# A change to a kernel

A Trainium2 kernel in raw Bass. Each change is traced through the code before it is run; then its result is given, and at the end why.

## The inputs

From the reference program:

~~~python
D_MODEL = 1024
BATCH = 1
SEQ = 512
DEPTH = 1
DEC_BATCH = 8
DEC_SEQ = 1
PAST_LEN = 4096
PAGE_SIZE = 128
W_CONF = D_MODEL // 2
CONF_K = 31
POOL_WINDOWS = (2, 4, 8, 16)
N_POOL_GROUPS = 4
W_POOL = D_MODEL // 2
POOL_GW = W_POOL // N_POOL_GROUPS
POOL_OUT_GW = D_MODEL // N_POOL_GROUPS
POOL_BUF = 15
W_SC = D_MODEL // 2
SC_K = 3
N_BRANCH = 3
SPLIT_SIZES = (W_CONF, W_CONF, W_POOL, W_SC, W_SC, W_SC, D_MODEL, D_MODEL, D_MODEL)
D_IN = 2 * W_CONF + W_POOL + 3 * W_SC + N_BRANCH * D_MODEL
N_GROUPS = 4
EXP_PER_GROUP = 4
N_EXPERTS = N_GROUPS * EXP_PER_GROUP
TOP_K_INNER = 2
D_FF_EXPERT = D_MODEL // 2
EPS = 1e-6
kernel_name = "hybrid_conv_pool_shortconv_hmoe_step"
~~~

The reference program's inputs, by name, type and shape:

~~~text
x_prompt: float32 [1, 512, 1024]
x_sample: float32 [8, 1, 1024]
state_conf: float32 [1, 8, 30, 512]
state_pool: float32 [1, 8, 15, 512]
state_sconv: float32 [1, 8, 2, 512]
c_prompt: float32 [1, 1024]
c_sample: float32 [8, 1024]
w_ada: float32 [1, 1024, 6144]
b_ada: float32 [1, 6144]
norm1_g: float32 [1, 1024]
norm2_g: float32 [1, 1024]
final_g: float32 [1024]
w_in: float32 [1, 1024, 6144]
conf_dw: float32 [1, 31, 512]
conf_dw_b: float32 [1, 512]
conf_ln_g: float32 [1, 512]
conf_ln_b: float32 [1, 512]
conf_pw: float32 [1, 512, 1024]
pool_w: float32 [1, 4, 128, 256]
pool_scale: float32 [1, 1024]
sc_dw: float32 [1, 3, 512]
sc_out: float32 [1, 512, 1024]
w_o: float32 [1, 1024, 1024]
router_g: float32 [1, 1024, 4]
router_g_b: float32 [1, 4]
router_e: float32 [1, 1024, 16]
router_e_b: float32 [1, 16]
exp_w1: float32 [1, 16, 1024, 512]
exp_w3: float32 [1, 16, 1024, 512]
exp_w2: float32 [1, 16, 512, 1024]
~~~

## The kernel

This version passes the check below. Parts that the changes do not touch are left out, as marked.

~~~python
from contextlib import ExitStack
import numpy as np
import concourse.bass as bass
from concourse import mybir
ALU = mybir.AluOpType
ACT = mybir.ActivationFunctionType
AX = mybir.AxisListType
F32 = mybir.dt.float32
F32R = mybir.dt.float32r
BF16 = mybir.dt.bfloat16
I32 = mybir.dt.int32
P = 128
D = 1024
KD = D // P
# ... lines 15 to 18 left out
NTILE = NP // P + 1
# ... lines 20 to 36 left out
SPLIT = 4
QUARTER = 1024
TURN = 12
N_IN = 4 * G_ADA
N_MIX = N_IN + 4 * G_IN
N_WO = N_MIX + 9
# ... lines 43 to 48 stand in the diff
Q_TURN = Q_SCALE + 2
AHEAD = 4
R_TAPS, R_STAPS, R_CB, R_LG, R_LB, R_N1, R_PS = 0, 31, 34, 35, 36, 37, 39
N_PARAM = 41
def trunk_step(nc, x_prompt, x_sample, state_conf, state_pool, state_sconv, c_prompt, c_sample, w_ada,
               b_ada, norm1_g, norm2_g, final_g, w_in, conf_dw, conf_dw_b, conf_ln_g, conf_ln_b, conf_pw,
               pool_w, pool_scale, sc_dw, sc_out, w_o, router_g, router_g_b, router_e, router_e_b, exp_w1,
# ... lines 56 to 62 stand in the diff
        def sb(name, shape, dt=F32):
            return ctx.enter_context(nc.sbuf_tensor(name, shape, dt))
        def sem(name):
            return ctx.enter_context(nc.semaphore(name))
        raw = sb("raw", [P, RAW, QUARTER])
        w_hi = sb("w_hi", [P, SPLIT, QUARTER], F32R)
        w_lo = sb("w_lo", [P, SPLIT, QUARTER], F32R)
        hT_hi = sb("hT_hi", [P, KD, NT], F32R)
        hT_lo = sb("hT_lo", [P, KD, NT], F32R)
        region_a = sb("region_a", [P, 3 * KD * NT])
        region_b = sb("region_b", [P, 13500])
        pT = sb("pT", [P, KW, N_PARAM])
        confT = sb("confT", [P, KW, ND, CK - 1])
        poolT = sb("poolT", [P, KW, ND, PB])
        sconvT = sb("sconvT", [P, KW, ND, SK - 1])
        cT_hi = sb("cT_hi", [P, KD, 16], F32R)
        cT_lo = sb("cT_lo", [P, KD, 16], F32R)
        scaleT = sb("scaleT", [P, KD, ND + 1])
        shiftT = sb("shiftT", [P, KD, ND + 1])
        ident = sb("ident", [P, P])
        onesK = sb("onesK", [P, P])
        before = sb("before", [P, P], BF16)
        ones16 = sb("ones16", [P, P], BF16)
        sums = sb("sums", [P, 4, 2 * NTILE])
        wrouter = sb("wrouter", [P, KD, NR])
        rbias = sb("rbias", [P, NR])
        small = sb("small", [P, 128])
        onehot_both = sb("onehot_both", [P, NTILE, NE], BF16)
        tok_id = sb("tok_id", [P, NTILE], I32)
        tile_no = sb("tile_no", [P, MAX_TILES], I32)
# ... lines 93 to 99 stand in the diff
            v = region[:, at:at + n]
            if len(dims) == 2:
                return v.rearrange("p (a b) -> p a b", b=dims[1])
            if len(dims) == 3:
                return v.rearrange("p (a b c) -> p a b c", b=dims[1], c=dims[2])
            return v
        def slot(ring, s, k):
            return ring[:, s, :].rearrange("p (k n) -> p k n", k=k)
        def raw_place(n, turn=None):
            if n < N_EXP:
                count, step = n // RAW + 1, TURN // RAW
                place = raw[:, n % RAW, :]
                ready = raw_ready[n % RAW]
            else:
                c = n - N_EXP
                if c % TURN < RAW:
                    s = (N_EXP + c % TURN) % RAW
                    place, ready = raw[:, s, :], raw_ready[s]
                    count = (N_EXP - s + RAW - 1) // RAW + c // TURN + 1
                else:
                    place, ready = more_raw[c % TURN - RAW], more_ready[c % TURN - RAW]
                    count = c // TURN + 1
                step = 1
            return place, ready, 16 * count if turn is None else turn * (16 * step) + 16 * count
        def split_slot(n):
            return (n - (N_WO - N_MIX) * (n >= N_WO)) % SPLIT
        def splits(n):
            return n + 1 - (N_WO - N_MIX) * (n >= N_WO)
        x_in = carve(region_a, 0, NTILE, D)
        conf_raw = carve(region_a, 5120, 2, W)
        pool_raw = carve(region_a, 6144, W)
        sconv_raw = carve(region_a, 6656, W)
        c_raw = carve(region_a, 7168, D)
        square_junk = carve(region_a, 8192, D)
        params = carve(region_a, 9216, W)[0:N_PARAM]
        zeros = square_junk
        gates = carve(region_a, 0, 3 * KD, NT)
        x1 = carve(region_a, 0, NTILE, D)
        bvec = carve(region_a, 5120, 5, D)
        G2, FG, G1, SH2, SC2 = range(5)
        sc2_dec = carve(region_a, 10240, D)
        n2b = carve(region_a, 11264, D)
        more_raw = [region_a[:, at:at + QUARTER] for at in range(7168, 12288, QUARTER)]
        mod = region_b[0:ND + 1, 0:6 * D]
        UA, UB, UC = CK - 1 + NT, PB + NT, SK - 1 + NT
        ua = carve(region_b, 0, KW, UA)
        va = carve(region_b, 2200, KW, NT)
        ub = carve(region_b, 4280, KW, UB)
        pooled = carve(region_b, 6420, KW, NT)
        uc = carve(region_b, 8500, KW, UC)
        sbr = carve(region_b, 10588, KW, NT)
        squares = carve(region_b, 0, KW, NT)
        rstdT = carve(region_b, 4280, NT)
        tail = carve(region_b, 8500, 3, W)[0:40]
        h2 = carve(region_b, 0, 2, D)
        h2T = carve(region_b, 2048, KD, P)
        t_row = carve(region_b, 3072, D)
        sq_row = carve(region_b, 4096, D)
        xg = carve(region_b, 5120, D)
        silu_t = carve(region_b, 7168, FF)
        act_t = carve(region_b, 7680, FF)
        y_t = carve(region_b, 8192, D)
        g1_dec = carve(region_b, 9216, D)
        sh2_dec = carve(region_b, 10240, D)
        g2_dec = carve(region_b, 11264, D)
        yg = [carve(region_b, at, 2, D) for at in (9216, 0, 5120, 7168)]
        more_raw.append(carve(region_b, 2048, QUARTER))
        xgT_hi, xgT_lo = (t[:, :, 0:P] for t in (hT_hi, hT_lo))
        actT_hi, actT_lo = (t[:, 0:KF, P:2 * P] for t in (hT_hi, hT_lo))
        tmp_a = sb("tmp_a", [P, UB])
        tmp_b = sb("tmp_b", [P, UB])
        sig = pooled[:, 2:4, :]
        rcount = sb("rcount", [P, 16])
# ... lines 173 to 178 left out
        const_ready = sem("const_ready")
        sums_ready = sem("sums_ready")
        conv_step = sem("conv_step")
        pool_chain = sem("pool_chain")
# ... lines 183 to 186 left out
        more_ready = [sem(f"more_ready{s}") for s in range(TURN - RAW)]
        hi_done = sem("hi_done")
        lo_done = sem("lo_done")
# ... lines 190 to 228 left out
        h2_ready = sem("h2_ready")
        h2_stored = [sem(f"h2_stored{i}") for i in range(2)]
        h2T_done = sem("h2T_done")
        h2T_ready = sem("h2T_ready")
        logit_done = sem("logit_done")
        logits_ready = sem("logits_ready")
        diff_ready = sem("diff_ready")
        exp_ready = sem("exp_ready")
# ... lines 237 to 246 stand in the diff
        silu_ready = sem("silu_ready")
        act_ready = sem("act_ready")
        actT_done = sem("actT_done")
        y_act = sem("y_act")
        y_dve = sem("y_dve")
# ... lines 252 to 256 left out
        share_ready = sem("share_ready")
# ... lines 258 to 260 left out
        dve_step = sem("dve_step")
        act_step = sem("act_step")
        route_at = [12288]
        def routing(*dims):
            route_at[0] += int(np.prod(dims))
            return carve(region_b, route_at[0] - int(np.prod(dims)), *dims)
        logits = routing(NTILE, NR)
        rank4 = routing(4)
        valid = routing(NTILE)
        gdiff, eq4, tmp4, gone, sel, one_a, one_b, exp_g = (routing(NTILE, 4) for _ in range(8))
        col1 = routing(NTILE, 6)
        work16 = routing(NTILE, NE)
        slotbase = routing(NTILE, NE)
        share = routing(2, NTILE)
        slot_f = routing(2, NTILE)
# ... lines 276 to 281 stand in the diff
        def rows(i):
            return P if i < NP // P else ND
        def halves(m):
            return ps[:, 2 * m:2 * m + 2, 0:HT]
        def split(ap):
# ... lines 287 to 304 left out
        def _(sp):
# ... lines 306 to 308 left out
            sp.dma_start(c_raw[0:ND, :], c_sample).then_inc(ld_c, 16)
            sp.dma_start(c_raw[ND:ND + 1, :], c_prompt).then_inc(ld_c, 16)
            def load(n, k, src):
                place, ready, _ = raw_place(n)
                sp.dma_start(place.rearrange("p (k n) -> p k n", k=k), src).then_inc(ready, 16)
            def column_group(view, first_n, i):
                for q in range(TURN):
                    sp.wait_ge(hi_done, TURN * i + (first_n + q - RAW + 1))
                    sp.wait_ge(lo_done, TURN * i + (first_n + q - RAW + 1))
                    g, k = q // 4, 2 * (q % 4)
                    load(first_n + q, 2, view[:, k:k + 2, bass.ds(i * (3 * COLS) + g * COLS, COLS)])
            for n in range(TURN):
                if n == RAW:
                    sp.dma_start(mod, b_ada[0].partition_broadcast(ND + 1)).then_inc(ld_mod, 16)
                    for dst, src in row_loads:
                        sp.dma_start(dst, src).then_inc(ld_rows, 16)
                    for i in range(NP // P):
                        sp.dma_start(x_in[:, i, :], x_prompt[0, i * P:(i + 1) * P, :]).then_inc(ld_x, 16)
                    sp.dma_start(x_in[0:ND, 4, :], x_sample.rearrange("b t d -> (b t) d")).then_inc(ld_x, 16)
                if n >= RAW:
                    sp.wait_ge(hi_done, n - RAW + 1)
                    sp.wait_ge(lo_done, n - RAW + 1)
                k = 2 * (n % 4)
                load(n, 2, ada_v[:, k:k + 2, n // 4 * COLS:(n // 4 + 1) * COLS])
            with sp.Fori(1, G_ADA // 3) as i:
                column_group(ada_v, 0, i)
            with sp.Fori(0, G_IN // 3) as i:
                column_group(in_v, N_IN, i)
            def free(n):
                if N_MIX <= n - RAW < N_WO:
                    sp.wait_ge(mix_done, 11 if n - RAW == N_MIX else 12 + 2 * (n - RAW - N_MIX))
                else:
                    sp.wait_ge(hi_done, splits(n - RAW))
                    sp.wait_ge(lo_done, splits(n - RAW))
# ... lines 343 to 348 left out
                    load(n, KW, w[0].rearrange("(k p) n -> p k n", p=P)[:, :, q * 256:(q + 1) * 256])
            for h in range(2):
                for q in range(4):
                    n = N_WO + 4 * h + q
                    free(n)
# ... lines 354 to 361 stand in the diff
                    sp.wait_ge(logits_ready, NTILE)
                    sp.wait_ge(h2T_ready, NTILE)
            def up_weights(c, wx, e, j):
                for q in range(4):
                    turn_free(c + q, j)
                    load(N_EXP + c + q, 2, wx[0, bass.ds(e, 1), 2 * q * P:(2 * q + 2) * P, :].rearrange("a (k p) n -> p (a k) n", p=P))
            def down_weights(c, e, j):
                for q in range(KF):
                    turn_free(c + q, j)
                    load(N_EXP + c + q, 1, exp_w2[0, bass.ds(e, 1), q * P:(q + 1) * P, :].rearrange("a p n -> p a n"))
            def expert_of(at):
                return sp.value_load(table[0:1, at], min_val=0, max_val=NE - 1)
            up_weights(0, exp_w1, 0, None)
            up_weights(4, exp_w3, 0, None)
            sp.wait_ge(table_ready, 4)
            last = sp.value_load(table[0:1, MAX_TILES + 1:MAX_TILES + 2], min_val=NE - 1, max_val=MAX_TILES - 1)
            up_weights(8, exp_w1, expert_of(slice(2, 3)), None)
            with sp.Fori(1, last) as j:
                up_weights(0, exp_w3, expert_of(bass.ds(j + 1, 1)), j)
                down_weights(4, expert_of(bass.ds(j, 1)), j)
                up_weights(8, exp_w1, expert_of(bass.ds(j + 2, 1)), j)
            up_weights(0, exp_w3, expert_of(bass.ds(last + 1, 1)), last)
            down_weights(4, expert_of(bass.ds(last, 1)), last)
            down_weights(8, expert_of(bass.ds(last + 1, 1)), last)
        @block.tensor
        def _(pe):
# ... lines 388 to 393 left out
            pe.wait_ge(const_ready, 2)
# ... lines 395 to 399 left out
            for n in range(N_IN):
                g, q = n // 4, n % 4
                pe.wait_ge(lo_done, n + 1)
                if q == 0 and g >= 3:
                    pe.wait_ge(mod_ready, g - 2)
                hi, lo = split_weights(n, 2)
                for k in range(2):
                    x = (cT_hi[:, 2 * q + k, :], cT_lo[:, 2 * q + k, :])
                    m = three(ps[0:16, 5 + g % 3, :], x, (hi[:, k, :], lo[:, k, :]), q == 0 and k == 0, q == 3 and k == 1)
# ... lines 409 to 439 left out
            with pe.Fori(0, G_IN // 3) as i:
                for n in range(TURN):
                    g, q = n // 4, n % 4
                    pe.wait_ge(lo_done, TURN * i + splits(N_IN + n))
                    hi, lo = split_weights(N_IN + n, 2)
                    for m in range(4):
# ... lines 446 to 450 left out
                        for k in range(2):
                            kk = 2 * q + k
                            first, final = kk == 0, kk == KD - 1
                            for w, x, start, stop in ((hi, hT_hi, first, False), (hi, hT_lo, False, False), (lo, hT_hi, False, final)):
# ... lines 455 to 501 left out
            def w_o_part(out, i, kk, w, k):
                n = rows(i)
                hi, lo = w
                x = (hT_hi[:, kk, i * P:i * P + n], hT_lo[:, kk, i * P:i * P + n])
                return three(out, x, (hi[:, k, :], lo[:, k, :]), kk == 0, kk == KD - 1)
            for q in range(4):
                pe.wait_ge(lo_done, splits(N_WO + q))
                for k in range(2):
# ... lines 510 to 513 left out
                    for i in range(NTILE):
                        mm = w_o_part(ps[0:rows(i), i, :], i, 2 * q + k, split_weights(N_WO + q, 2), k)
                mm.then_inc(quarter_used, 1)
            def w_o_tile(i):
                if i >= 2:
                    pe.wait_ge(t_ready, i - 1)
                for q in range(4):
                    pe.wait_ge(lo_done, splits(N_WO + 4 + q))
                    for k in range(2):
                        mm = w_o_part(ps[0:rows(i), 5 + i % 2, :], i, 2 * q + k, split_weights(N_WO + 4 + q, 2), k)
# ... lines 524 to 527 left out
            def router_tile(i):
                n = rows(i)
# ... lines 530 to 549 left out
                    pe.matmul(ps[:, 7, i * NE:(i + 1) * NE], (before if j == i else ones16)[:, :], oh[:, j, :], start=(j == 0), stop=(j == i))
            for j in range(NTILE):
                mm = pe.matmul(ps[:, 7, NTILE * NE:(NTILE + 1) * NE], ones16[:, :], oh[:, j, :], start=(j == 0), stop=(j == NTILE - 1))
            mm.then_inc(count_done, 1)
            def turn_rows(j):
                pe.wait_ge(xg_ready, 16 * j + 16)
# ... lines 556 to 561 stand in the diff
                    pe.wait_ge(lo_done, TURN * j + splits(n))
                    hi, lo = split_weights(n, 2)
                    for k in range(2):
                        kk = 2 * q + k
                        mm = three(ps[:, bank, :], (xgT_hi[:, kk, :], xgT_lo[:, kk, :]), (hi[:, k, :], lo[:, k, :]), kk == 0, kk == KD - 1)
                    mm.then_inc(quarter_used, 1)
            def down(c, j):
                for q in range(KF):
                    n = N_EXP + c + q
                    pe.wait_ge(lo_done, TURN * j + splits(n))
                    x = (actT_hi[:, q, :], actT_lo[:, q, :])
                    for h in range(2):
                        hs = slice(h * COLS, (h + 1) * COLS)
                        mm = three(ps[:, 4 + h, :], x, (w_hi[:, split_slot(n), hs], w_lo[:, split_slot(n), hs]), q == 0, q == KF - 1)
                    mm.then_inc(quarter_used, 1)
            def turn_product(j):
                pe.wait_ge(act_ready, j + 1)
# ... lines 579 to 591 stand in the diff
            pe.wait_ge(silu_ready, 1)
            up(8, 0, 0)
            def w3_of(j):
                pe.wait_ge(act_ready, j)
                up(0, j, 1)
            def w2_of(c, turn, jn, y_before):
                pe.wait_ge(actT_lo_done, jn)
                pe.wait_ge(y_act, y_before)
                pe.wait_ge(y_dve, y_before)
# ... lines 601 to 606 stand in the diff
                pe.wait_ge(xgT_lo_done, j + 2)
                pe.wait_ge(silu_ready, j + 1)
                up(8, j, 0)
            w3_of(last)
            w2_of(4, last, last, before_last)
            turn_product(last)
            w2_of(8, last, last + 1, last)
        @block.scalar
        def _(act):
            steps = [0]
            def link(ins):
                steps[0] += 1
                ins.then_inc(act_step, 1)
                act.wait_ge(act_step, steps[0])
            def hi(n, turn=None):
                place, ready, count = raw_place(n, turn)
                act.wait_ge(ready, count)
                if splits(n) > SPLIT or turn is not None:
                    act.wait_ge(quarter_used, splits(n) - SPLIT if turn is None else turn * TURN + (splits(n) - SPLIT))
                act.activation(w_hi[:, split_slot(n), :], place, ACT.Copy).then_inc(hi_done, 1)
# ... lines 627 to 630 left out
            for n in range(N_IN):
                hi(n)
                if Q_NORM <= n < Q_NORM + NTILE:
# ... lines 634 to 639 left out
                    act.activation(square_junk[0:rows(i), :], x_in[0:rows(i), i, :], ACT.Square, accum_out=sums[0:rows(i), 0, i:i + 1]).then_inc(ssq_ready, 1)
# ... lines 641 to 650 left out
            for q in range(7):
                hi(N_IN + q)
# ... lines 653 to 663 left out
            for g in range(G_IN):
                if g == 9:
                    act.wait_ge(y_zeroed, 16 * (MAX_TILES - NE))
# ... lines 667 to 684 left out
                for q in range(4 * g + 7, min(4 * g + 11, 4 * G_IN)):
                    hi(N_IN + q)
# ... lines 687 to 707 left out
            for q in range(2):
                hi(N_WO + q)
            for j in range(KD):
                act.wait_ge(merged, KD + j + 1)
                act.activation(hT_hi[:, j, :], gates[:, KD + j, :], ACT.Copy).then_inc(m_hi_done, 1)
                if j in (3, 5):
                    hi(N_WO + 2 + j // 5)
# ... lines 715 to 719 left out
            act.dma_start(bvec[:, FG, :], final_g.partition_broadcast(P)).then_inc(ld_bcast, 16)
            act.wait_ge(out_stored, 16 * 9)
            for n, dst in enumerate((g1_dec, sh2_dec, sc2_dec, g2_dec)):
                act.dma_start(dst[0:ND, :], mod_dram[0:ND, n * D:(n + 1) * D]).then_inc(ld_dec, 16)
            for i in range(NP // P):
                act.dma_start(x1[:, i, :], x_prompt[0, i * P:(i + 1) * P, :]).then_inc(ld_x, 16)
# ... lines 726 to 737 stand in the diff
                if i >= 1:
                    act.wait_ge(logit_done, i)
                for half, bank in ((0, i), (1, 7)):
# ... lines 741 to 746 stand in the diff
            def silu_tile(j):
                act.wait_ge(quarter_used, TURN * j + splits(N_EXP - 1))
                act.wait_ge(act_ready, j)
                act.activation(silu_t, ps[:, 0, :], ACT.Silu).then_inc(silu_ready, 1)
            def turned_rows_out(j):
                act.wait_ge(xgT_done, j + 1)
# ... lines 753 to 756 left out
                act.activation(y_t[:, 0:COLS], ps[:, 4, :], ACT.Copy).then_inc(y_act, 1)
            def y_store(jn, jm):
                act.wait_ge(y_act, jn)
                act.wait_ge(y_dve, jn)
                act.dma_start(y_dram[bass.ds(jm * P, P), :], y_t).then_inc(y_stored, 16)
# ... lines 762 to 771 stand in the diff
            turned_rows_out(0)
            his(4, 8)
            act.wait_ge(quarter_used, splits(N_EXP + 3))
            act.activation(silu_t, ps[:, 0, :], ACT.Silu).then_inc(silu_ready, 1)
            his(8, 11)
            turned_rows_out(1)
            turned_product_out(0)
            his(11, 15)
            with act.Fori(1, last) as j:
                his(3, 4, j)
                silu_tile(j)
                his(4, 8, j)
                turned_rows_out(j + 1)
                his(8, 11, j)
                y_out(j - 1, TURN * j + splits(N_EXP + 7))
                turned_product_out(j)
                his(11, 12, j)
                y_store(j, j - 1)
                his(12, 15, j)
            his(3, 4, last)
            silu_tile(last)
            his(4, 11, last)
            y_out(before_last, TURN * last + splits(N_EXP + 7))
            y_store(last, before_last)
            turned_product_out(last)
            his(11, 12, last)
            y_out(last, TURN * last + splits(N_EXP + 11))
            y_store(last + 1, last)
            act.wait_ge(share_ready, 1)
            def scale_first(i):
                n = rows(i)
                act.wait_ge(yg_ready[i % 4][0], 16 * (i // 4 + 1))
                act.activation(yg[i % 4][0:n, 0, :], yg[i % 4][0:n, 0, :], ACT.Copy, scale=share[0:n, 0, i:i + 1]).then_inc(yg_scaled, 1)
            scale_first(0)
            for i in range(NTILE):
                n = rows(i)
# ... lines 808 to 817 left out
        @block.gpsimd
        def _(pool):
            pool.memset(ident[:, :], 0.0).then_inc(pool_chain, 1)
            pool.memset(before[:, :], 1.0).then_inc(pool_chain, 1)
            pool.memset(onesK[:, :], 1.0 / W).then_inc(pool_chain, 1)
# ... lines 823 to 829 stand in the diff
            pool.affine_select(out=before[:, :], in_=before[:, :], compare_op=ALU.is_gt, fill=0.0, base=0,
                               pattern=[[1, P]], channel_multiplier=-1).then_inc(const_ready, 1)
            pool.wait_ge(set_free[0], 1)
            pool.memset(zeros, 0.0).then_inc(pool_chain, 1)
# ... lines 834 to 862 stand in the diff
            pool.sem_inc(gather_free, 1)
            for i in range(NTILE):
                n = rows(i)
                if i >= 4:
                    pool.wait_ge(x2_ready, 1)
                for k in range(2):
                    pool.indirect_dma_start(yg[i % 4][0:n, k, :], None, y_dram, bass.IndirectOffsetOnAxis(ap=slot_i[0:n, k, i:i + 1], axis=0)).then_inc(yg_ready[i % 4][k], 16)
                if i >= 3:
                    for t in ((0,) if i == 3 else range(1, NTILE)):
                        pool.wait_ge(moe_ready, t + 1)
                        pool.tensor_tensor(x1[0:rows(t), t, :], x1[0:rows(t), t, :], yg[t % 4][0:rows(t), 1, :], ALU.add).then_inc(x2_ready, 1)
        @block.vector
        def _(dve):
            steps = [0]
            def link(ins, signal=None, value=0):
                if signal is None:
                    steps[0] += 1
                ins.then_inc(dve_step if signal is None else signal, 1)
                dve.wait_ge(dve_step if signal is None else signal, steps[0] if signal is None else value)
            def rsqrt(ms, root, out, tmp, n_root):
                dve.wait_ge(root_ready, n_root)
                link(dve.reciprocal(out, root))
# ... lines 885 to 891 left out
            def rest(out, whole, first):
                return dve.tensor_tensor(out, whole, first.bitcast(F32), ALU.subtract)
            def lo(n, turn=None):
                count = splits(n) if turn is None else turn * TURN + splits(n)
                dve.wait_ge(hi_done, count)
                rest(w_lo[:, split_slot(n), :], raw_place(n)[0], w_hi[:, split_slot(n), :]).then_inc(lo_done, 1)
# ... lines 898 to 919 left out
            def scale_out():
# ... lines 921 to 923 left out
                for h in range(2):
                    s = dve.tensor_tensor(scaleT[:, 4 * h:4 * h + 4, :], scaleT[:, 4 * h:4 * h + 4, :],
                                          pT[:, :, R_N1 + h:R_N1 + h + 1].broadcast_to([P, KW, ND + 1]), ALU.mult)
# ... lines 927 to 945 left out
            for n in range(N_IN + 4):
                lo(n)
# ... lines 948 to 959 left out
                elif 3 <= i < 6:
                    for t in range(2 * i - 6, min(2 * i - 4, NTILE)):
                        dve.tensor_scalar(x_in[0:rows(t), t, :], x_in[0:rows(t), t, :], sums[0:rows(t), 3, t:t + 1], None, ALU.mult).then_inc(xn_ready, 1)
# ... lines 963 to 977 left out
            for q in range(4, 7):
                lo(N_IN + q)
# ... lines 980 to 992 left out
            def conv_sampled():
                prod = confT[:, :, :, :]
                for c in range(KW):
                    s = dve.tensor_tensor(prod[:, c, :, :], confT[:, c, :, :], pT[:, c:c + 1, 0:CK - 1].broadcast_to([P, ND, CK - 1]), ALU.mult)
# ... lines 997 to 999 left out
                link(dve.tensor_reduce(va_d, prod, AX.X, ALU.add))
                link(dve.tensor_tensor(dec, ua_d, pT[:, :, CK - 1:CK].broadcast_to([P, KW, ND]), ALU.mult))
                link(dve.tensor_tensor(va_d, va_d, dec, ALU.add))
                dve.tensor_tensor(va_d, va_d, pT[:, :, R_CB:R_CB + 1].broadcast_to([P, KW, ND]), ALU.add).then_inc(conv_ready, 1)
            def pooling(g):
# ... lines 1005 to 1016 left out
                link(dve.tensor_reduce(tot, poolT[:, g, :, PB - (w - 1):PB], AX.X, ALU.add))
# ... lines 1018 to 1037 left out
            for q in range(7, 4 * G_IN):
# ... lines 1039 to 1042 left out
                lo(N_IN + q)
# ... lines 1044 to 1074 left out
            for base, first in ((12, 2 * KD), (20, 0)):
                if base == 20:
                    lo(N_WO)
                    lo(N_WO + 1)
                for j in range(KD):
                    s = unit(base + j)
                    tmp = (tmp_a, tmp_b)[j % 2][:, 0:NT]
                    link(dve.tensor_tensor(split(tmp), halves(s), split(gates[:, first + j, :]), ALU.mult), set_free[s], free_at(base + j))
                    dve.tensor_tensor(gates[:, KD + j, :], gates[:, KD + j, :], tmp, ALU.add).then_inc(merged, 1)
                    if base == 20 and j:
                        merged_rest(j - 1)
                        if j in (4, 6):
                            lo(N_WO + j // 2)
# ... lines 1088 to 1091 left out
            dve.memset(valid[:, 0:NTILE - 1], 1.0)
            link(dve.memset(valid[:, NTILE - 1:NTILE], 0.0))
            dve.memset(valid[0:ND, NTILE - 1:NTILE], 1.0)
            link(dve.memset(logits[:, :, :], 0.0))
            for q in range(4, 8):
                lo(N_WO + q)
            dve.wait_ge(ld_bcast, 16 * 6)
            dve.wait_ge(ld_dec, 16 * 4)
            link(dve.scalar_tensor_tensor(bvec[:, SC2, :], bvec[:, SC2, :], 1.0, n2b, ALU.add, ALU.mult))
# ... lines 1101 to 1106 stand in the diff
                link(dve.tensor_scalar(sums[0:n, 1, col:col + 1], sums[0:n, 0, col:col + 1], 1.0 / D, EPS, ALU.mult, ALU.add), ms_ready, n_root)
                rsqrt(sums[0:n, 1, col:col + 1], sums[0:n, 2, col:col + 1], sums[0:n, 3, col:col + 1], sums[0:n, 2, col:col + 1], n_root)
                return sums[0:n, 3, col:col + 1]
            def logit_tile(i):
                n = rows(i)
                dve.wait_ge(logit_done, i + 1)
                dve.tensor_tensor(logits[0:n, i, :], ps[0:n, i, 0:NR], rbias[0:n, :], ALU.add).then_inc(logits_ready, 1)
            for i in range(NTILE):
                n = rows(i)
# ... lines 1116 to 1118 left out
                else:
                    dve.wait_ge(quarter_used, splits(N_WO + 7))
# ... lines 1121 to 1125 left out
                if i >= 2:
                    dve.wait_ge(h2T_done, i - 1)
                    dve.wait_ge(h2_stored[i % 2], 16 * (i // 2))
                sc2 = bvec[0:n, SC2, :] if prompt else sc2_dec[0:ND, :]
                link(dve.scalar_tensor_tensor(h2[0:n, i % 2, :], x1[0:n, i, :], r, sc2, ALU.mult, ALU.mult))
                shift = bvec[0:n, SH2, :] if prompt else sh2_dec[0:ND, :]
# ... lines 1132 to 1139 stand in the diff
                link(dve.tensor_reduce(col1[:, :, 0], rank_tmp, AX.X, ALU.max))
                link(dve.tensor_tensor(out, rank_tmp, col1[:, :, 0:1].broadcast_to(T5), ALU.is_equal))
            glog, elog = logits[:, :, 0:NG], logits[:, :, NG:NR]
            link(dve.tensor_reduce(col1[:, :, 0], glog, AX.X, ALU.max))
            link(dve.tensor_tensor(gdiff, glog, col1[:, :, 0:1].broadcast_to(T5), ALU.subtract), diff_ready, 1)
            link(dve.tensor_scalar(eq4, gdiff, 0.0, None, ALU.is_equal))
            first_of(eq4, tmp4, gone)
            link(dve.tensor_tensor(gone, gone, valid[:, :, None].broadcast_to(T5), ALU.mult))
            e44 = elog.rearrange("p t (g j) -> p t g j", g=NG)
            w44 = work16.rearrange("p t (g j) -> p t g j", g=NG)
            link(dve.tensor_tensor(w44, e44, gone[:, :, :, None].broadcast_to([P, NTILE, NG, EG]), ALU.mult))
            link(dve.tensor_reduce(sel, work16.rearrange("p t (g j) -> p t j g", g=NG), AX.X, ALU.add))
            link(dve.tensor_reduce(col1[:, :, 1], sel, AX.X, ALU.max))
            link(dve.tensor_tensor(sel, sel, col1[:, :, 1:2].broadcast_to(T5), ALU.subtract))
            link(dve.tensor_scalar(eq4, sel, 0.0, None, ALU.is_equal))
            first_of(eq4, tmp4, one_a)
            link(dve.scalar_tensor_tensor(sel, one_a, -1.0e30, sel, ALU.mult, ALU.add))
            link(dve.tensor_reduce(col1[:, :, 2], sel, AX.X, ALU.max), diff_ready, 2)
            link(dve.tensor_tensor(eq4, sel, col1[:, :, 2:3].broadcast_to(T5), ALU.is_equal))
            first_of(eq4, tmp4, one_b)
            for one, oh in ((one_a, onehot[:, 0]), (one_b, onehot[:, 1])):
# ... lines 1161 to 1172 stand in the diff
            for full in range(2, (NT + P - 1) // P):
                link(dve.scalar_tensor_tensor(tiles16, count16, float(full * P), tiles16, ALU.is_gt, ALU.add))
            src, dst = scan_a, scan_b
            link(dve.tensor_copy(src, tiles16))
            for s in (1, 2, 4, 8):
                dve.tensor_copy(dst[:, 0:s], src[:, 0:s])
                link(dve.tensor_tensor(dst[:, s:NE], src[:, s:NE], src[:, 0:NE - s], ALU.add))
                src, dst = dst, src
            ends = src
            link(dve.tensor_tensor(dst, ends, tiles16, ALU.subtract))
            link(dve.tensor_scalar(dst, dst, float(P), None, ALU.mult))
            link(dve.tensor_tensor(slotbase, ps[:, 7, 0:NTILE * NE].rearrange("p (t e) -> p t e", e=NE),
                                   dst[:, None, :].broadcast_to([P, NTILE, NE]), ALU.add))
# ... lines 1186 to 1191 stand in the diff
            link(dve.tensor_reduce(tile_f, cmp, AX.X, ALU.add))
            dve.tensor_copy(table[:, 1:MAX_TILES + 1], tile_f).then_inc(table_ready, 1)
# ... lines 1194 to 1199 stand in the diff
                dve.wait_ge(actT_done, j)
                dve.tensor_tensor(act_t, ps[:, 1, :], silu_t, ALU.mult).then_inc(act_ready, 1)
            def turned_rows_rest(j):
                dve.wait_ge(xgT_hi_done, j + 1)
                rest(xgT_lo, ps[:, 2:4, :].rearrange("p b (k t) -> p (b k) t", k=4), xgT_hi).then_inc(xgT_lo_done, 1)
            def turned_product_rest(j):
                dve.wait_ge(actT_hi_done, j + 1)
                rest(actT_lo, ps[:, 6, :].rearrange("p (k t) -> p k t", k=KF), actT_hi).then_inc(actT_lo_done, 1)
            def y_out(jm, used):
# ... lines 1209 to 1237 stand in the diff
            los(7, 11, last)
            y_out(before_last, TURN * last + splits(N_EXP + 7))
            turned_product_rest(last)
            los(11, 12, last)
            y_out(last, TURN * last + splits(N_EXP + 11))
            for i in range(NTILE + 1):
                if i < NTILE:
                    n = rows(i)
# ... lines 1246 to 1248 left out
                    link(dve.scalar_tensor_tensor(y[0:n, 1, :], y[0:n, 1, :], share[0:n, 1, i:i + 1], y[0:n, 0, :], ALU.mult, ALU.add))
                    g2 = bvec[0:n, G2, :] if i < NP // P else g2_dec[0:ND, :]
                    dve.tensor_tensor(y[0:n, 1, :], y[0:n, 1, :], g2, ALU.mult).then_inc(moe_ready, 1)
                if i:
                    t = i - 1
                    r = norm_rows(t, NTILE + t, 2 * NTILE + t + 1, 3 + NTILE + t)
                    dve.scalar_tensor_tensor(x1[0:rows(t), t, :], x1[0:rows(t), t, :], r, bvec[0:rows(t), FG, :], ALU.mult, ALU.mult).then_inc(out_ready, 1)
# ... lines 1256 to 1261 left out
def kernel(**inputs):
# ... lines 1263 to 1266 left out
    for name in _INS:
        a = np.ascontiguousarray(inputs[name])
        arrays[f"in_{name}_dram"] = a
        args.append(nc.dram_tensor(f"in_{name}_dram", a.shape, mybir.dt.from_np(a.dtype), kind="ExternalInput").ap())
    for i, shape in enumerate(_OUTS):
        args.append(nc.dram_tensor(f"out_{i}_dram", shape, F32, kind="ExternalOutput").ap())
# ... lines 1273 to 1275 left out
~~~

## The check

Each version is built for the chip and then run in the instruction-level simulator with its race detector on. The run must end, and the outputs must be finite and agree with the reference within bounds. A version can fail by a data race, a semaphore race, a deadlock, NaN or inf, wrong values, a read of memory that it has not written, or a refusal by the build. The simulator fills memory that was never written with NaN and refuses most reads of bytes that still belong to an earlier tile.

## Change 1, to the kernel above

~~~diff
--- before.py
+++ after.py
@@ -43,6 +43,7 @@
 N_EXP = N_WO + 8
 MAX_TILES = NE + 2 * NT // P
 NR = NG + NE
+DEPTH = 8
 Q_PARAMS = 11
 Q_NORM = 13
 Q_SCALE = 20
@@ -56,7 +57,6 @@
                exp_w3, exp_w2, y_prompt, y_sample, conf_p, conf_s, pool_p, pool_s, sconv_p, sconv_s):
     mod_dram = nc.dram_tensor("mod_rows", [ND + 1, 4 * D], F32, kind="Internal").ap()
     h2_dram = nc.dram_tensor("h2_rows", [NT, D], F32, kind="Internal").ap()
-    slot_dram = nc.dram_tensor("slot_tokens", [MAX_TILES * P, 1], I32, kind="Internal").ap()
     y_dram = nc.dram_tensor("expert_rows", [MAX_TILES * P, D], F32, kind="Internal").ap()
     ctx = ExitStack()
     with ctx:
@@ -93,7 +93,7 @@
         slot_i = sb("slot_i", [P, 2, NTILE], I32)
         table = sb("table", [P, MAX_TILES + 3], I32)
         slot_idx = sb("slot_idx", [P, 1], I32)
-        zslot = sb("zslot", [P, MAX_TILES], I32)
+        slot_no = sb("slot_no", [P, P], I32)
         ps = ctx.enter_context(nc.psum_tensor("ps", [P, 8, 512], F32))
         def carve(region, at, *dims):
             n = int(np.prod(dims))
@@ -237,10 +237,11 @@
         onehot_ready = sem("onehot_ready")
         count_done = sem("count_done")
         slots_ready = sem("slots_ready")
+        tokens_marked = sem("tokens_marked")
+        slots_moved = sem("slots_moved")
+        tokens_found = sem("tokens_found")
+        slot_idx_ready = sem("slot_idx_ready")
         table_ready = sem("table_ready")
-        slots_zeroed = sem("slots_zeroed")
-        slots_stored = sem("slots_stored")
-        slot_idx_ready = sem("slot_idx_ready")
         xg_ready = sem("xg_ready")
         gather_free = sem("gather_free")
         xgT_done = sem("xgT_done")
@@ -276,6 +277,10 @@
         count16, tiles16, scan_a, scan_b = (routing(NE) for _ in range(4))
         tile_f = routing(MAX_TILES)
         cmp = routing(MAX_TILES, NE)
+        tok_f = routing(NTILE)
+        slot_rel = routing(2, NTILE)
+        in_slot = carve(region_b, 0, 2 * NTILE, P)
+        slot_no_f = carve(region_b, 1280, P)
         onehot = routing(2, NTILE, NE)
         exp_in = (gdiff, col1[:, :, 2])
         exp_out = (exp_g, col1[:, :, 5])
@@ -354,8 +359,8 @@
                     load(n, 2, wo_v[:, 2 * q:2 * q + 2, h * COLS:(h + 1) * COLS])
             def turn_free(c, j):
                 if j is not None:
-                    sp.wait_ge(hi_done, TURN * j + splits(N_EXP + c - TURN))
-                    sp.wait_ge(lo_done, TURN * j + splits(N_EXP + c - TURN))
+                    sp.wait_ge(hi_done, TURN * j + (splits(N_EXP + c) - DEPTH))
+                    sp.wait_ge(lo_done, TURN * j + (splits(N_EXP + c) - DEPTH))
                 elif c < RAW:
                     free(N_EXP + c)
                 elif c == RAW:
@@ -556,6 +561,11 @@
                 for k in range(KD):
                     t = pe.transpose(ps[:, 2 + k // 4, (k % 4) * P:(k % 4 + 1) * P], xg[:, k * P:(k + 1) * P], ident[:, :])
                 t.then_inc(xgT_done, 1)
+            def find_tokens(j):
+                pe.wait_ge(tokens_marked, j + 1)
+                for c in range(2 * NTILE):
+                    t = pe.matmul(ps[:, 7, 0:1], in_slot[:, c, :], tok_f[:, c % NTILE:c % NTILE + 1], start=(c == 0), stop=(c == 2 * NTILE - 1))
+                t.then_inc(tokens_found, 1)
             def up(c, j, bank):
                 for q in range(4):
                     n = N_EXP + c + q
@@ -579,13 +589,18 @@
                 for k in range(KF):
                     t = pe.transpose(ps[:, 6, k * P:(k + 1) * P], act_t[:, k * P:(k + 1) * P], ident[:, :])
                 t.then_inc(actT_done, 1)
+            find_tokens(0)
             pe.wait_ge(table_ready, 4)
             last = pe.value_load(table[0:1, MAX_TILES + 1:MAX_TILES + 2], min_val=NE - 1, max_val=MAX_TILES - 1)
             before_last = pe.value_load(table[0:1, MAX_TILES + 2:MAX_TILES + 3], min_val=NE - 2, max_val=MAX_TILES - 2)
             turn_rows(0)
+            pe.wait_ge(slot_idx_ready, 1)
+            find_tokens(1)
             pe.wait_ge(xgT_lo_done, 1)
             up(0, 0, 0)
             up(4, 0, 1)
+            pe.wait_ge(slot_idx_ready, 2)
+            find_tokens(2)
             turn_rows(1)
             turn_product(0)
             pe.wait_ge(xgT_lo_done, 2)
@@ -601,6 +616,8 @@
                 down(c, turn)
             with pe.Fori(1, last) as j:
                 w3_of(j)
+                pe.wait_ge(slot_idx_ready, j + 2)
+                find_tokens(j + 2)
                 turn_rows(j + 1)
                 w2_of(4, j, j, j - 1)
                 turn_product(j)
@@ -726,12 +743,17 @@
             act.dma_start(x1[0:ND, 4, :], x_sample.rearrange("b t d -> (b t) d")).then_inc(ld_x, 16)
             for q in range(4, 8):
                 hi(N_WO + q)
+            def his(first, end, j=None):
+                for c in range(first, end):
+                    hi(N_EXP + c, j)
             for i in range(NTILE):
                 n = rows(i)
                 act.wait_ge(x1_ready, i + 1)
                 act.activation(sq_row[0:n, :], x1[0:n, i, :], ACT.Square, accum_out=sums[0:n, 0, i:i + 1]).then_inc(ssq_ready, 1)
                 act.wait_ge(ms_ready, 3 + i)
                 act.activation(sums[0:n, 2, i:i + 1], sums[0:n, 1, i:i + 1], ACT.Sqrt).then_inc(root_ready, 1)
+                if i == NTILE - 1:
+                    his(0, 2)
                 act.wait_ge(h2_ready, i + 1)
                 act.dma_start(h2_dram[i * P:i * P + n, :], h2[0:n, i % 2, :]).then_inc(h2_stored[i % 2], 16)
                 act.wait_ge(h2T_done, i + 1)
@@ -741,6 +763,7 @@
                     out = act.activation(h2T[:, 4 * half:4 * half + 4, 0:n],
                                          ps[:, bank, :].rearrange("p (k t) -> p k t", k=4)[:, :, 0:n], ACT.Copy)
                 out.then_inc(h2T_ready, 1)
+            his(2, 4)
             for n in range(2):
                 act.wait_ge(diff_ready, n + 1)
                 act.activation(exp_out[n], exp_in[n], ACT.Exp).then_inc(exp_ready, 1)
@@ -762,10 +785,6 @@
             def turned_product_out(j):
                 act.wait_ge(actT_done, j + 1)
                 act.activation(actT_hi, ps[:, 6, :].rearrange("p (k t) -> p k t", k=KF), ACT.Copy).then_inc(actT_hi_done, 1)
-            def his(first, end, j=None):
-                for c in range(first, end):
-                    hi(N_EXP + c, j)
-            his(0, 4)
             act.wait_ge(table_ready, 4)
             last = act.value_load(table[0:1, MAX_TILES + 1:MAX_TILES + 2], min_val=NE - 1, max_val=MAX_TILES - 1)
             before_last = act.value_load(table[0:1, MAX_TILES + 2:MAX_TILES + 3], min_val=NE - 2, max_val=MAX_TILES - 2)
@@ -823,7 +842,7 @@
             pool.memset(ones16[:, :], 1.0).then_inc(pool_chain, 1)
             pool.iota(tok_id[:, :], [[P, NTILE]], base=0, channel_multiplier=1).then_inc(pool_chain, 1)
             pool.iota(tile_no[:, :], [[1, MAX_TILES]], base=0, channel_multiplier=0).then_inc(pool_chain, 1)
-            pool.memset(zslot[:, :], 0).then_inc(pool_chain, 1)
+            pool.iota(slot_no[:, :], [[1, P]], base=0, channel_multiplier=0).then_inc(pool_chain, 1)
             pool.wait_ge(pool_chain, 7)
             pool.affine_select(out=ident[:, :], in_=ident[:, :], compare_op=ALU.not_equal, fill=1.0, base=0,
                                pattern=[[-1, P]], channel_multiplier=1).then_inc(const_ready, 1)
@@ -834,29 +853,17 @@
             pool.wait_ge(pool_chain, 8)
             for t in range(NE, MAX_TILES):
                 pool.dma_start(y_dram[t * P:(t + 1) * P, :], zeros).then_inc(y_zeroed, 16)
-            pool.dma_start(slot_dram.rearrange("(p t) a -> p (t a)", p=P), zslot[:, :]).then_inc(slots_zeroed, 16)
-            pool.wait_ge(slots_ready, 1)
-            pool.wait_ge(slots_zeroed, 16)
-            for k in range(2):
-                for i in range(NTILE):
-                    n = rows(i)
-                    pool.indirect_dma_start(slot_dram, bass.IndirectOffsetOnAxis(ap=slot_i[0:n, k, i:i + 1], axis=0),
-                                            tok_id[0:n, i:i + 1], None).then_inc(slots_stored, 16)
-            pool.wait_ge(slots_stored, 16 * 2 * NTILE)
+            for p in range(2):
+                pool.wait_ge(h2_stored[p], 16 * ((NTILE + 1 - p) // 2))
             def gather(j, first):
-                if not first:
-                    pool.wait_ge(xg_ready, 16 * j)
-                pool.dma_start(slot_idx[:, :], slot_dram[bass.ds(j * P, P), :]).then_inc(slot_idx_ready, 16)
-                pool.wait_ge(slot_idx_ready, 16 * j + 16)
+                pool.wait_ge(slot_idx_ready, j + 1)
                 if not first:
                     pool.wait_ge(xgT_done, j)
-                for p in range(2):
-                    pool.wait_ge(h2_stored[p], 16 * ((NTILE + 1 - p) // 2))
                 pool.sem_inc(gather_free, 1)
                 pool.indirect_dma_start(xg, None, h2_dram, bass.IndirectOffsetOnAxis(ap=slot_idx[:, :], axis=0)).then_inc(xg_ready, 16)
+            gather(0, True)
             pool.wait_ge(table_ready, 4)
             n_tiles = pool.value_load(table[0:1, 0:1], min_val=NE, max_val=MAX_TILES)
-            gather(0, True)
             with pool.Fori(1, n_tiles) as j:
                 gather(j, False)
             pool.wait_ge(y_stored, 16 * n_tiles)
@@ -1101,6 +1108,9 @@
             link(dve.scalar_tensor_tensor(sc2_dec[0:ND, :], sc2_dec[0:ND, :], 1.0, n2b[0:ND, :], ALU.add, ALU.mult))
             dve.wait_ge(ld_x, 2 * 16 * NTILE)
             dve.wait_ge(ld_router, 64)
+            def los(first, end, j=None):
+                for c in range(first, end):
+                    lo(N_EXP + c, j)
             def norm_rows(i, col, n_ssq, n_root):
                 n = rows(i)
                 dve.wait_ge(ssq_ready, n_ssq)
@@ -1132,8 +1142,20 @@
                 dve.tensor_tensor(h2[0:n, i % 2, :], h2[0:n, i % 2, :], shift, ALU.add).then_inc(h2_ready, 1)
                 if i:
                     logit_tile(i - 1)
+            los(0, 2)
             logit_tile(NTILE - 1)
             dve.wait_ge(logits_ready, NTILE)
+            def mark_tokens(done=None):
+                if done is not None:
+                    dve.wait_ge(tokens_found, done)
+                dve.tensor_tensor(in_slot, slot_rel.rearrange("p k t -> p (k t)")[:, :, None].broadcast_to([P, 2 * NTILE, P]),
+                                  slot_no_f[:, None, :].broadcast_to([P, 2 * NTILE, P]), ALU.is_equal).then_inc(tokens_marked, 1)
+                dve.wait_ge(tokens_marked, (0 if done is None else done) + 1)
+                dve.tensor_scalar(slot_rel, slot_rel, -float(P), None, ALU.add).then_inc(slots_moved, 1)
+                dve.wait_ge(slots_moved, (0 if done is None else done) + 1)
+            def tokens_out(j):
+                dve.wait_ge(tokens_found, j + 1)
+                dve.tensor_copy(slot_idx[:, :], ps[:, 7, 0:1]).then_inc(slot_idx_ready, 1)
             T5 = [P, NTILE, 4]
             def first_of(eq, rank_tmp, out):
                 link(dve.tensor_tensor(rank_tmp, eq, rank4[:, None, :].broadcast_to(T5), ALU.mult))
@@ -1161,12 +1183,6 @@
                 link(dve.tensor_tensor(oh.rearrange("p t (g j) -> p t g j", g=NG), gone[:, :, :, None].broadcast_to([P, NTILE, NG, EG]),
                                        one[:, :, None, :].broadcast_to([P, NTILE, NG, EG]), ALU.mult))
             dve.tensor_tensor(onehot_both[:, :, :], onehot[:, 0], onehot[:, 1], ALU.add).then_inc(onehot_ready, 1)
-            dve.wait_ge(exp_ready, 2)
-            link(dve.tensor_reduce(col1[:, :, 3], exp_out[0], AX.X, ALU.add))
-            link(dve.tensor_scalar(col1[:, :, 4], col1[:, :, 5], 1.0, None, ALU.add))
-            link(dve.tensor_tensor(col1[:, :, 4], col1[:, :, 4], col1[:, :, 3], ALU.mult))
-            link(dve.reciprocal(share[:, 0, :], col1[:, :, 4]))
-            link(dve.tensor_tensor(share[:, 1, :], share[:, 0, :], col1[:, :, 5], ALU.mult), share_ready, 1)
             dve.wait_ge(count_done, 1)
             link(dve.tensor_copy(count16, ps[:, 7, NTILE * NE:(NTILE + 1) * NE]))
             link(dve.tensor_scalar(tiles16, count16, float(P), 1.0, ALU.is_gt, ALU.add))
@@ -1186,6 +1202,14 @@
             for k in range(2):
                 link(dve.tensor_tensor(work16, onehot[:, k], slotbase, ALU.mult))
                 link(dve.tensor_reduce(slot_f[:, k, :], work16, AX.X, ALU.add))
+            dve.wait_ge(const_ready, 2)
+            link(dve.tensor_copy(slot_no_f, slot_no[:, :]))
+            link(dve.tensor_copy(tok_f, tok_id[:, :]))
+            link(dve.tensor_tensor(tok_f, tok_f, valid, ALU.mult))
+            link(dve.tensor_copy(slot_rel, slot_f))
+            mark_tokens()
+            los(2, 4)
+            tokens_out(0)
             dve.tensor_copy(slot_i[:, :, :], slot_f).then_inc(slots_ready, 1)
             link(dve.tensor_copy(tile_f, tile_no[:, :]))
             link(dve.tensor_tensor(cmp, ends[:, None, :].broadcast_to([P, MAX_TILES, NE]), tile_f[:, :, None].broadcast_to([P, MAX_TILES, NE]), ALU.is_le))
@@ -1194,6 +1218,13 @@
             dve.tensor_scalar(table[:, MAX_TILES + 1:MAX_TILES + 2], ends[:, NE - 1:NE], -1.0, None, ALU.add).then_inc(table_ready, 1)
             dve.tensor_scalar(table[:, MAX_TILES + 2:MAX_TILES + 3], ends[:, NE - 1:NE], -2.0, None, ALU.add).then_inc(table_ready, 1)
             dve.tensor_copy(table[:, 0:1], ends[:, NE - 1:NE]).then_inc(table_ready, 1)
+            mark_tokens(1)
+            dve.wait_ge(exp_ready, 2)
+            link(dve.tensor_reduce(col1[:, :, 3], exp_out[0], AX.X, ALU.add))
+            link(dve.tensor_scalar(col1[:, :, 4], col1[:, :, 5], 1.0, None, ALU.add))
+            link(dve.tensor_tensor(col1[:, :, 4], col1[:, :, 4], col1[:, :, 3], ALU.mult))
+            link(dve.reciprocal(share[:, 0, :], col1[:, :, 4]))
+            link(dve.tensor_tensor(share[:, 1, :], share[:, 0, :], col1[:, :, 5], ALU.mult), share_ready, 1)
             def product_tile(j, used):
                 dve.wait_ge(quarter_used, used)
                 dve.wait_ge(silu_ready, j + 1)
@@ -1209,29 +1240,32 @@
                 dve.wait_ge(quarter_used, used)
                 dve.wait_ge(y_stored, jm * 16)
                 dve.tensor_copy(y_t[:, COLS:D], ps[:, 5, :]).then_inc(y_dve, 1)
-            def los(first, end, j=None):
-                for c in range(first, end):
-                    lo(N_EXP + c, j)
-            los(0, 4)
             dve.wait_ge(table_ready, 4)
             last = dve.value_load(table[0:1, MAX_TILES + 1:MAX_TILES + 2], min_val=NE - 1, max_val=MAX_TILES - 1)
             before_last = dve.value_load(table[0:1, MAX_TILES + 2:MAX_TILES + 3], min_val=NE - 2, max_val=MAX_TILES - 2)
             turned_rows_rest(0)
-            los(4, 11)
+            tokens_out(1)
+            los(4, 6)
+            mark_tokens(2)
+            los(6, 11)
             dve.wait_ge(quarter_used, splits(N_EXP + 7))
             dve.wait_ge(silu_ready, 1)
             dve.tensor_tensor(act_t, ps[:, 1, :], silu_t, ALU.mult).then_inc(act_ready, 1)
             turned_rows_rest(1)
+            tokens_out(2)
             turned_product_rest(0)
+            mark_tokens(3)
             los(11, 15)
             with dve.Fori(1, last) as j:
                 los(3, 7, j)
                 product_tile(j, TURN * j + splits(N_EXP + 3))
                 los(7, 8, j)
                 turned_rows_rest(j + 1)
+                tokens_out(j + 2)
                 los(8, 11, j)
                 y_out(j - 1, TURN * j + splits(N_EXP + 7))
                 turned_product_rest(j)
+                mark_tokens(j + 3)
                 los(11, 15, j)
             los(3, 7, last)
             product_tile(last, TURN * last + splits(N_EXP + 3))
~~~

### Trace

1. The hunks in order.
- `DEPTH = 8`; `slot_dram` and `zslot` go; `slot_no` [P,P] I32 comes.
- Semaphores: `tokens_marked`, `slots_moved`, `tokens_found` added; `slots_zeroed`, `slots_stored` removed.
- region_b: `tok_f`, `slot_rel` by `routing`; `in_slot` at 0..1279; `slot_no_f` at 1280..1407.
- SP `turn_free`: threshold becomes `TURN*j + splits(N_EXP+c) - 8`.
- PE: `find_tokens` writes `ps[:, 7, 0:1]`, for j = 0, 1, 2 and j+2 in the loop.
- ACT: `his(0,2)` and `his(2,4)` move earlier.
- Pool: iota into `slot_no`; scatter removed; `gather` waits `slot_idx_ready >= j+1`; `gather(0)` moves up.
- DVE: `los(0,2)`, `los(2,4)` move earlier; `mark_tokens`, `tokens_out` added; the share block moves later.

2. Space. NTILE = 5 (`x_in[0:ND, 4, :]`), NT = 520, NE = 16, NR = 20, MAX_TILES = 16 + 8 = 24. Routing from 12288: 100+4+5+160+30+80+80+10+10+64+24+384 = 951, plus 5+10+160 = 1126, ending at 13414 < 13500. `slot_no` adds 416 bytes a partition over `zslot`. The SBUF total is not formed here, RAW being left out.

3. `turn_free`. Turn j, quarter c loads global quarter g = 12j + c. With c < RAW it goes to `raw[s]`, otherwise to `more_raw[c-RAW]`; the place depends only on c. Its previous occupant is quarter g-12. The new wait needs the split of quarter g-8, a higher count than before. Can that lock? The load of g needs hi/lo of g-8; `hi(g-8)` needs `quarter_used` of g-12 and its own load, issued earlier. PE use of g-12 needs no load beyond g-12. Turn 0 loads have `j=None` and are unchanged. The wait only looks back, so no cycle forms.

4. `in_slot` and `slot_no_f` overlay `h2` (0..2047). Readers of `h2` on other engines are the PE transposes and ACT's `dma_start(h2_dram..., h2[0:n, i % 2, :]).then_inc(h2_stored[i % 2], 16)`. DVE writes `slot_no_f` (inside `h2[:,1]`, 1024..2047) and `in_slot` (all of `h2[:,0]`, part of `h2[:,1]`). The transposes are covered: logits of tile 4 follow `h2T_ready`, which follows `h2T_done`, and DVE waits `logits_ready >= NTILE`.

5. Are the stores finished? DVE's printed wait is `dve.wait_ge(h2_stored[i % 2], 16 * (i // 2))` for i >= 2. At i=2 it waits `h2_stored[0] >= 16` (tile 0), at i=3 `h2_stored[1] >= 16` (tile 1), at i=4 `h2_stored[0] >= 32` (tile 2). The stores of tile 3 (`h2_stored[1]` to 32) and tile 4 (`h2_stored[0]` to 48) are never waited by DVE there. Up to its writes of `slot_no_f` and `in_slot` the new block waits only `count_done`, `const_ready >= 2` and its own links. Does a chain carry it? ACT issues the store and continues to `h2T_done`, with no wait on `h2_stored` in the printed lines. The Trainium skill, "DMA: Bandwidth & Descriptors", states that only the full completion increment shows a DMA has finished; issuing it orders nothing. The waits for 48 and 32 stand on Pool, before `gather(0)`, which itself follows `slot_idx_ready >= 1` and so comes after the DVE writes; no Pool signal reaches DVE earlier. So `tensor_copy(slot_no_f, slot_no)` writes words 1280..1407 on 128 partitions unordered against the tile 3 store, and `mark_tokens()` writes 0..1023 on partitions 0..7 unordered against the tile 4 store. Lines 1116-1118, 1121-1125 and 530-549 are left out. A wait for tile 4's store could not stand in the DVE lines, since they precede `h2_ready` of tile 4. This is a write-after-read race on SBUF.

6. In the passing code the next writer of region_b 0..2047 was the gather into `yg[1]`, issued by Pool after its own `h2_stored` waits. The unordered writer is new.

7. Token search values. `slot_rel` starts as `slot_f` and loses 128 per mark; `in_slot[p, c, s]` is 1 where the slot equals s. The matmul contracts over partitions: lhsT [128,128], rhs [128,1], giving the token id per slot, 0 for empty slots, as `zslot` gave. Invalid rows of tile 4 have `onehot` 0, so slot 0, but `tok_f` is masked by `valid`. Index c = k*5 + t matches `c % NTILE`. Ids up to 519 are integers in fp32. Whether the builder accepts a one-column fp32 matmul is not shown; the copy to I32 reads PSUM on DVE, which is legal.

8. Bank 7. `find_tokens(0)` has `start=True`, clearing bits only, after `tokens_marked >= 1`, which follows DVE's linked reads of `count16` and `slotbase`. `find_tokens(1)` waits `slot_idx_ready >= 1`, after `tokens_out(0)` read the bank; loop j waits j+2 before `find_tokens(j+2)`. Bank 7 accesses stay serial.

9. `in_slot` reuse. `mark_tokens(m)` waits `tokens_found >= m`, after `find_tokens(m-1)` read it. The last call is `mark_tokens(last+2)` at j = last-1, needing `find_tokens(last+1)`, which PE runs at j = last-1. The gather into `yg[1]` follows `y_stored >= 16*n_tiles`, hence the final `y_dve`, hence that mark. Closed.

10. `slot_idx` reuse. `tokens_out(1)` follows `turned_rows_rest(0)`, chained to `xgT_hi_done`, `xgT_done` and `xg_ready >= 16`. In the loop `tokens_out(j+2)` follows `turned_rows_rest(j+1)`, so gather j+1 has completed. n_tiles = last+1 gathers need counts up to last+1; DVE gives last+2.

11. Deadlock in the prologue. DVE `los(2,4)` needs `hi` of quarters 2, 3, whose loads are c < RAW and whose `quarter_used` waits are on w_o quarters. `mark_tokens(1)` needs `find_tokens(0)`, done. PE `find_tokens(1)` follows `turn_rows(0)`; DVE `tokens_out(1)` needs only that. `los(4,6)` needs `up(0,0,0)`, which needs `xgT_lo_done >= 1`, given earlier. `mark_tokens(2)` precedes `los(6,11)`; `up(4,0,1)` needs los up to 8 and then `find_tokens(2)` has its mark. `los(8,11)` needs use of quarters 4..6, reached without `find_tokens(2)`. In the loop PE's `find_tokens(j+2)` needs `mark_tokens(j+2)` and `tokens_out(j+1)` from DVE's trip j-1, both issued before `los(11,15,j-1)`. No cycle.

12. `his(0,2)` at i = 4 needs `quarter_used >= splits(N_WO+5)`; DVE at the last tile already waited `splits(N_WO + 7)` in the printed `else`. `hi` overwrites `w_hi` slots only after that count.

13. Removed waits. `pool.wait_ge(slots_ready, 1)` goes. Pool later reads `slot_i`; it waits `table_ready >= 4`, raised by later DVE instructions, and `y_stored`, far down a chain through DVE links. This is at most a later, weaker fault. The first Exp now follows `his(2,4)`, and DVE waits `exp_ready >= 2` later, without a cycle.

14. Weighing. No certain build refusal or deadlock appears. The fault met first is step 5: DVE's writes of `slot_no_f` and `in_slot` over `h2` lack any order against the `h2_dram` stores of tiles 3 and 4. The forecast is a data race reported there.

Verdict before the run: it fails with a data race (chance of passing: 17 in 100).

### Result

The version failed with a data race.

~~~text
RaceCondition: Single-core race (core 0)
WRITE(region_b) without proper synchronization with prior op READ(region_b) that updates h2_stored1 to 32, but this WRITE only waited on h2_stored1 >= 16. The prior op is SDMA packets on HWDGE queue of Activation (qActDynamicHW) engines 0,1,2,3,4,5,6,7,8,9,10,11,12,13,14,15 (#32 on engine 0).
Prior Instruction I-3420 : ACT DMACopy wait:S[h2_ready]>=4 out=[dt.float32@h2_rows_set+393216:[[1024, 128], [1, 1024]]] in=[dt.float32@region_b_set+1024:[[13500, 128], [1, 1024]]] queue=qActDynamicHW mode=Copy oob_is_err=True cce_op=AluOpType.bypass single_packet=False ant_dge_precooked=True  update:S[h2_stored1]+=16
Current Instruction I-4975 : DVE TensorCopy wait:S[const_ready]>=2 out=[dt.float32@region_b_set+1280:[[13500, 128], [1, 128]]] in=[dt.int32@slot_no_set:[[128, 128], [1, 128]]]  update:S[dve_step]++1
~~~

## Trying a fix

Step 5 found it: I-3420 is tile 3's store reading `h2[:, 1]` from word 1024, I-4975 is `tensor_copy(slot_no_f, slot_no)` at 1280, and DVE holds `h2_stored1` only at 16, not 32. `in_slot` likewise needs `h2_stored[0]` at 48 before `mark_tokens()`.

~~~diff
--- before.py
+++ after.py
@@ -1204,4 +1204,6 @@
                 link(dve.tensor_reduce(slot_f[:, k, :], work16, AX.X, ALU.add))
             dve.wait_ge(const_ready, 2)
+            for p in range(2):
+                dve.wait_ge(h2_stored[p], 16 * ((NTILE + 1 - p) // 2))
             link(dve.tensor_copy(slot_no_f, slot_no[:, :]))
             link(dve.tensor_copy(tok_f, tok_id[:, :]))
~~~

The waits are for 48 and 32, the full totals of three and two stores, so both halves of `h2` are free before `slot_no_f` and `in_slot` are written. ACT issues all five stores without needing a later DVE signal, so no cycle arises. The remaining risk is a fault hidden so far: the one-column fp32 matmul, reuse of `slot_idx`, or the later `slot_i` read without `slots_ready`. These appear ordered in the printed lines, so passing is likelier. Chance of passing: 80 in 100.

The patched version passed the check.

The run confirms the missing order between the `h2_dram` stores and DVE's writes, in the build and the simulator only; the patched version was not run on a chip. The patch cures the fault and keeps the whole change. DVE now marks tokens only after all five stores, which buffers laid over both halves of `h2` require. Carving `in_slot` and `slot_no_f` over words that nothing else still reads or writes would be another mend. The wait for 48 was not tested alone.

## Why change 1 failed

The rule comes from the Trainium skill, "DMA: Bandwidth & Descriptors": a DMA is known finished only at its full semaphore increment. The store and DVE's slot-reuse wait also stand in the passing kernel. There the next printed writer of those words was Pool's gather into `yg[1]`, behind Pool's own waits.

On a chip a late store would put slot numbers into `h2_dram` rows and corrupt expert inputs; how often is not run.

The trace in hindsight. Step 5 decided it. One clause there is false: "no Pool signal reaches DVE earlier". Pool's `const_ready` does, but it is raised before Pool's `h2_stored` waits and orders nothing here.

Step 3 is false in "a higher count than before" for c = 0..3: there `N_EXP + c - TURN` lies below `N_WO`, so `splits` did not subtract 9, the old wait was for quarter g-3, and the new count (g-8) is lower by 5. It is higher, by 4, only for c >= 4, and it still covers the previous occupant g-12. Step 3 is also false in "PE use of g-12 needs no load beyond g-12": `up(8, 0, 0)` stands behind `xgT_lo_done >= 2`, which DVE raises after `los(6, 11)`, so quarter 8 needs the loads up to quarter 10; those are turn 0 loads and close no cycle.

The second fault of step 5, `in_slot` against the tile 4 store, was not reached by the first run; the patched version orders it too.

The pass settles, in the build and the simulator only, step 7's one-column matmul, step 13's `slot_i` doubt and the deadlock checks.

Left-out lines carried step 4 (logits after `h2T_ready`), step 10 (`xgT_hi_done`), step 11 ("c < RAW"; six `more_raw` places imply RAW = 6) and step 12 (the condition above the `else`).

To carry over. When a new buffer is carved over words that a DMA store reads, run the writer engine's waits on that store's semaphore to the last trip and compare them with the final count. If they fall short, look for another engine that waits for the full count and then signals the writer before the write. A wait that only guards slot reuse inside a loop does not by itself cover the last stores.
